# A change to a kernel

A Trainium2 kernel in Tile. Each change is traced through the code before it is run; then its result is given, and at the end why.

## The inputs

From the reference program:

~~~python
D_MODEL = 1024
BATCH = 1
SEQ = 256
DEPTH = 2
HEAD_DIM = 64
N_HEADS_MOBA = 4
N_HEADS_FOX = 4
N_HEADS_MLA = 4
N_HEADS_DIL = 4
W_MOBA = N_HEADS_MOBA * HEAD_DIM
W_FOX = N_HEADS_FOX * HEAD_DIM
W_DIL = N_HEADS_DIL * HEAD_DIM
MOBA_BLOCK = 256
MOBA_TOPK = 3
MOBA_Q_CHUNK = 64
Q_BLOCK = 128
MLA_Q_RANK = 192
MLA_KV_RANK = 128
MLA_NOPE_DIM = 64
MLA_ROPE_DIM = 32
MLA_V_DIM = 64
MLA_Q_UP = N_HEADS_MLA * (MLA_NOPE_DIM + MLA_ROPE_DIM)
MLA_KV_UP = N_HEADS_MLA * (MLA_NOPE_DIM + MLA_V_DIM)
W_MLA = N_HEADS_MLA * MLA_V_DIM
DILATED_CONFIGS = ((128, 1), (512, 4), (2048, 16))
ROPE_THETA = 10000.0
RMS_EPS = 1e-6
D_FF = -(-8 * D_MODEL // (3 * 256)) * 256
IN_SIZES = (3 * W_MOBA, 3 * W_FOX, N_HEADS_FOX, MLA_Q_RANK, MLA_KV_RANK, MLA_ROPE_DIM, 3 * W_DIL)
D_IN = 3 * W_MOBA + 3 * W_FOX + N_HEADS_FOX + MLA_Q_RANK + MLA_KV_RANK + MLA_ROPE_DIM + 3 * W_DIL
MIX_WIDTH = W_MOBA + W_FOX + W_MLA + W_DIL
CHUNK = 64
D_FF_2 = 2816
CONV_W = D_MODEL
CONV_K = 3
def setup_inputs(seed=0):
    out = dict(first_inputs(seed))
    for name, value in second_inputs(seed + 1).items():
        if name != "x":
            out[name + "_2"] = value
    return out
def setup_inputs(seed=0):
    import zlib
    import numpy as np
    out = dict(_drawn_inputs(seed))
    spreads = {}
    factors = {'g_mla_q': 8.0,
     'g_mla_kv': 5.022,
     'ffn1_post_2': 3.288,
     'b_gate_2': 26.604,
     'b_pool_group_2': 8.0,
     'pool_scale_2': 2.949,
     'ffn2_pre_2': 2.682,
     'ffn2_post_2': 3.986}
    for name, (base, spread) in spreads.items():
        noise = np.random.default_rng([zlib.crc32(name.encode()), seed]).standard_normal(out[name].shape)
        drawn = base * np.exp(spread * noise) if base else spread * noise
        out[name] = __import__('jax').numpy.asarray(drawn.astype(out[name].dtype))
    for name, factor in factors.items():
        out[name] = (out[name] * factor).astype(out[name].dtype)
    return out
~~~

## The kernel

This version passes the check below. Parts that the changes do not touch are left out, as marked.

~~~python
import heapq
import math
from collections import deque
from contextlib import ExitStack
import numpy as np
import concourse.bass as bass
import concourse.tile as tile
from concourse import mybir
from concourse._compat import with_exitstack
F32 = mybir.dt.float32
F32R = mybir.dt.float32r
BF16 = mybir.dt.bfloat16
I32 = mybir.dt.int32
AF = mybir.ActivationFunctionType
OP = mybir.AluOpType
P = 128
D = 1024
# ... lines 18 to 20 left out
DEPTH = 2
EPS = 1e-6
NEG = -1.0e30
TWO_PI = 2.0 * math.pi
C1 = 6.28125
# ... lines 26 to 38 stand in the diff
        self.done = False
        self.ready = 0.0
class Clock:
    def __init__(self):
        self.T = 0.0
        self.eng = {"a": 0.0, "d": 0.0, "p": 0.0}
        self.heap = []
# ... lines 46 to 51 stand in the diff
        return t
    def spawn(self, gen, at=0.0):
        t = Task(gen)
        self.push(t, at)
        return t
# ... lines 57 to 59 left out
    def run_next(self):
        at, _, t = heapq.heappop(self.heap)
        self.T = max(self.T, at)
        was, self.inside = self.inside, True
        try:
            self.push(t, next(t.gen))
        except StopIteration as e:
            t.done = True
            t.ready = e.value if e.value is not None else self.T
        self.inside = was
    def tick(self):
        if self.inside:
            return
        while self.heap and self.heap[0][0] <= self.T:
            self.run_next()
        self.bg()
    def wait(self, t):
        assert not self.inside
        while not t.done:
            self.run_next()
            self.bg()
        self.T = max(self.T, t.ready)
    def until(self, *tasks):
        for t in tasks:
            while not t.done:
# ... lines 85 to 88 left out
class Slots:
    def __init__(self, clk, tiles):
        self.clk = clk
        self.free = deque((t, 0.0) for t in tiles)
    def get(self):
        while not self.free:
            yield self.clk.T + 0.25
        t, at = self.free.popleft()
        if at > self.clk.T:
            yield at
        return t
    def take(self):
        while not self.free:
            self.clk.run_next()
        t, at = self.free.popleft()
        return t
# ... lines 105 to 111 stand in the diff
    one = ctx.enter_context(tc.tile_pool(name="one", bufs=1))
    smp = ctx.enter_context(tc.tile_pool(name="smp", bufs=1))
# ... lines 114 to 123 stand in the diff
    hL = [hXL[:, :, h * P:(h + 1) * P] for h in range(2)]
    mhalf = one.tile([P, 1], F32, name="mhalf")
# ... lines 126 to 132 stand in the diff
        smn[0] += 1
        return smt[smn[0] % len(smt)][:, :n]
    def row_ap(i, n):
        return bass.AP(tensor=rows.tensor, offset=rows.offset + i * D, ap=[[0, P], [1, n]])
    def load_row(tag, i):
        nc.sync.dma_start(grow[tag], row_ap(i, D))
    def later(at, f, *a):
        def g():
            f(*a)
            return
            yield
        return ck.spawn(g(), at)
    def act(o, i, f, n, dep=0.0, **kw):
        nc.scalar.activation(o, i, f, **kw)
        return ck.use("a", 0.08 + 0.00084 * n + (0.09 if "accum_out" in kw else 0.0), dep + LAT)
    def dve(n, dep=0.0, fast=False):
        return ck.use("d", 0.1 + (0.00055 if fast else 0.00105) * n, dep + LAT)
    def pe(cost):
        ck.T += cost
    def tr(o, i):
        nc.tensor.transpose(o, i, ident)
        pe(0.11)
# ... lines 155 to 165 left out
        ck.tick()
    wslots = deque((one.tile([P, 1024], F32R, name=f"wh{i}"), one.tile([P, 1024], F32R, name=f"wl{i}"))
# ... lines 168 to 177 stand in the diff
            st["dma"] += 1
    def split():
        H, L = wslots.popleft()
# ... lines 181 to 187 stand in the diff
        st["split"] += 1
        issue()
# ... lines 190 to 196 stand in the diff
    ck.bg = background
    def unit():
        i = st["use"]
        while i not in split_out:
            if wslots:
                split()
            else:
                assert ck.heap, "no room for weights"
# ... lines 205 to 214 stand in the diff
        if len(parts) == 2:
            nc.vector.scalar_tensor_tensor(ms, parts[0], eps, parts[1], op0=OP.add, op1=OP.add)
        else:
            nc.vector.tensor_scalar(ms, parts[0], eps, None, op0=OP.add)
        t = dve(1, dep)
        r = small() if out is None else out
        nc.gpsimd.tensor_tensor(r, ms, mhalf, op=OP.pow)
        return r, ck.use("p", 0.46, t + LAT)
    def sumsq(src, scale, dep=0.0):
        n = src.shape[-1]
        a = small()
        return a, act(junk[:, :n], src, AF.Square, n, dep, scale=scale, accum_out=a)
    def evac_split(src, dH, dL, n, dep=0.0):
        t = act(dH, src, AF.Copy, n, dep)
# ... lines 229 to 247 stand in the diff
        xx = xt[h]
# ... lines 249 to 263 stand in the diff
                b = yield from scr.get()
                nc.vector.tensor_scalar(b, xx[:, i * 512:(i + 1) * 512], r, None, op0=OP.mult)
                hs.append((b, dve(512, tt, fast=True)))
# ... lines 267 to 276 stand in the diff
        for i in range(2):
            a, t = sumsq(y[i], c / 32, ck.T)
            ss.append(a)
            b = yield from scr.get()
# ... lines 281 to 283 left out
            yg.append(b)
        r, t = rstd(ss, max(t, t2), c * c * EPS)
        yield t - 0.3
        xd = []
        for i in range(2):
            s = slice(i * 512, (i + 1) * 512)
            nc.vector.scalar_tensor_tensor(xt[h][:, s], yg[i], r, xt[h][:, s], op0=OP.mult, op1=OP.add)
            t = dve(560, t)
            xd.append(t)
# ... lines 293 to 311 stand in the diff
        return b
    def ffn(n_, half, nxt, fp):
        t0 = ck.T
        later(t0 + 25, load_row, "gpost", n_)
        ss_ = Slots(ck, [fp.tile([P, 256], F32, name=f"s{i}") for i in range(2)])
        fs_ = Slots(ck, [fp.tile([P, 256], F32, name=f"f{i}") for i in range(3)])
        ft_ = [Slots(ck, [(fp.tile([P, 2, P], F32R, name=f"fH{h}{i}"), fp.tile([P, 2, P], F32R, name=f"fL{h}{i}"))
# ... lines 319 to 324 stand in the diff
            nc.vector.scalar_tensor_tensor(f, b[:, 256:], r2[n_][h], s, op0=OP.mult, op1=OP.mult)
            t = dve(256, t)
# ... lines 327 to 329 left out
            k = yield from banks.get()
            for i in range(2):
                tr(k[:, i * P:(i + 1) * P], f[:, i * P:(i + 1) * P])
            fs_.put(f, ck.T)
            fT[c, h] = yield from ft_[h].get()
            t = evac_split(k[:, :256].rearrange("p (a t) -> p a t", a=2), fT[c, h][0], fT[c, h][1], 256, ck.T)
            banks.put(k, t)
# ... lines 337 to 349 stand in the diff
                if h == 1:
                    done(u)
            fT[c, h] = ck.spawn(fchain(c, h, b), ck.T)
            chains[c, h] = fT[c, h]
# ... lines 354 to 360 stand in the diff
            fH, fL = fT[c, h]
            last_c = c == NCH - 1
            seq = [(n, k) for n in range(2) for k in range(2)] if last_c else [(n, k) for k in range(2) for n in range(2)]
            for n, k in seq:
                H, L, _ = dW[c][k]
                w = slice(n * 512, (n + 1) * 512)
                mm3(yacc[h][n], fH[:, k, :], fL[:, k, :], H[:, w], L[:, w],
                    c == 0 and k == 0, last_c and k == 1)
                if h == 1 and n == 1:
                    done(dW[c][k])
# ... lines 371 to 376 left out
        for f, c, h in order:
            f(c, h)
# ... lines 379 to 405 stand in the diff
        u0 = yield from scr.get()
        t = t0[:, :w].rearrange("p (n a d) -> p n a d", n=n, a=2)
        u = u0[:, :w].rearrange("p (n a d) -> p n a d", n=n, a=2)
        cb = tab[:, 0].rearrange("p (o a) d -> p o a d", o=1).to_broadcast([P, n, 2, d])
        nc.vector.tensor_mul(t, src, cb)
        dve(w, dep)
        for a in range(2):
            sb = tab[:, 1, a:a + 1, :].to_broadcast([P, n, d])
            nc.vector.tensor_mul(u[:, :, a, :], src[:, :, 1 - a, :], sb)
# ... lines 415 to 417 left out
        scr.put(t0, e2)
        scr.put(u0, e2)
        return e, e2
    def block1(n_, l, ap, tabs, nxt):
# ... lines 422 to 428 stand in the diff
        lgs = Slots(ck, [ap.tile([P, 512], F32, name=f"lg{i}") for i in range(2)])
        pts = Slots(ck, [ap.tile([P, 512], F32, name=f"pt{i}") for i in range(3)])
# ... lines 431 to 433 left out
        later(ck.T + 40, load_row, "gpost", n_)
        V, tk = {}, {}
        ATT = mybir.AxisListType.X
        def group(grp, h, q, k, scale, mask, PT, deps):
# ... lines 438 to 440 left out
            sp = yield from banks.get()
# ... lines 442 to 445 left out
            lg = yield from lgs.get()
# ... lines 447 to 550 left out
        def mlachain(h, b):
# ... lines 552 to 571 left out
            for a, t in ((rq, t1), (rk, t2)):
# ... lines 573 to 575 left out
                nc.gpsimd.tensor_tensor(o, a, mhalf, op=OP.pow)
                t = ck.use("p", 0.46, t + LAT)
                nc.gpsimd.tensor_tensor(o, o, r2[n_][h], op=OP.mult)
                sc.append((o, ck.use("p", 0.3, t)))
            (rq, t1), (rk, t2) = sc
            z = yield from zs.get()
            nc.vector.scalar_tensor_tensor(z[:, :192], b[:, 4:196], rq, gq[:, :192], op0=OP.mult, op1=OP.mult)
            dve(192, t1)
            nc.vector.scalar_tensor_tensor(z[:, 192:320], b[:, 196:324], rk, gq[:, 192:320], op0=OP.mult, op1=OP.mult)
# ... lines 585 to 587 left out
            tb = yield from banks.get()
            tr(tb[:, 0:P], z[:, 0:P])
            tr(tb[:, P:2 * P], z[:, 192:320])
            tr(tb[:64, 2 * P:3 * P], z[:, P:192])
# ... lines 592 to 596 left out
            t = evac_split(t3[:64, 2], cH[:64, 2], cL[:64, 2], 128)
# ... lines 598 to 623 stand in the diff
            tk["am", h] = ck.spawn(attend(0, h, qm, km, vget("m"), 0.125, cau, True,
# ... lines 625 to 627 left out
        def cumchain():
            yield from ck.until(tk["mla", 0], tk["mla", 1])
            ct = yield from banks.get()
            nc.tensor.matmul(ct[:, 0:4], cs[:, CST_U:CST_U + P], lf[0], start=True, stop=True)
            nc.tensor.matmul(ct[:, 4:8], cs[:, CST_U + P:CST_U + S], lf[0], start=True, stop=False)
            nc.tensor.matmul(ct[:, 4:8], cs[:, CST_U:CST_U + P], lf[1], start=False, stop=True)
            pe(0.2)
            t = act(cum, ct[:, :8].rearrange("p (h n) -> p h n", h=2), AF.Copy, 8, ck.T, scale=-8.0)
            banks.put(ct, t)
            return t
        tcum = ck.spawn(cumchain(), ck.T)
        def headchain(h, z, T, n):
            tb = yield from banks.get()
            for k in range(4):
                tr(tb[:n, k * P:(k + 1) * P], z[:, k * n:(k + 1) * n])
            t = act(T[:n, :, h * P:(h + 1) * P], tb[:n].rearrange("p (a t) -> p a t", a=4), AF.Copy, 512, ck.T)
            banks.put(tb, t)
            return t
        def foxchain(h, b, Tq, Tk):
            b4 = b.rearrange("p (a n d) -> p a n d", a=2, n=4)
            zz = []
            for a in range(2):
                z = yield from zs.get()
                z3 = z[:, :260].rearrange("p (n d) -> p n d", n=4)
                t = act(z3[:, :, :64], b4[:, a], AF.Copy, 256, ck.T, scale=r2[n_][h])
# ... lines 653 to 658 left out
                zz.append((z, t))
            banks.put(b, t)
            for (z, t), T in zip(zz, (Tq, Tk)):
                yield t + 0.1
# ... lines 663 to 674 stand in the diff
                                          lambda hd, n, T=Tk: T[:65, hd, :n], vget("f"), 0.125, cau, False,
                                          [tk["f", i] for i in range(h + 1)], [tk["vv", i] for i in range(h + 1)], ff),
                                   ck.T + 2 * h)
        def upchain(h, b, b2, Tq, Tk):
            z = yield from zs.get()
            z3 = z[:, :384].rearrange("p (n d) -> p n d", n=4)
            b3 = b[:, :384].rearrange("p (n d) -> p n d", n=4)
            act(z3[:, :, :64], b3[:, :, :64], AF.Copy, 256, ck.T)
            e, t1 = yield from rope(z3[:, :, 64:].rearrange("p n (a d) -> p n a d", a=2),
                                    b3[:, :, 64:].rearrange("p n (a d) -> p n a d", a=2), t32[h], 4, 16, ck.T)
            banks.put(b, e)
            z2 = yield from zs.get()
            z4 = z2[:, :384].rearrange("p (n d) -> p n d", n=4)
            b4 = b2.rearrange("p (n a d) -> p n a d", n=4, a=2)
            t2 = act(z4[:, :, :64], b4[:, :, 0, :], AF.Copy, 256, ck.T)
# ... lines 690 to 692 left out
            t3 = act(t.rearrange("p (n d) -> p n d", n=4), b4[:, :, 1, :], AF.Copy, 256)
# ... lines 694 to 700 left out
        uq, uk = unit(), unit()
        Tq2, Tk2 = qks.take(), qks.take()
        for h in range(2):
            ck.wait(tk["mla", h])
# ... lines 705 to 710 left out
            tk["u", h] = ck.spawn(upchain(h, b, b2, Tq2, Tk2), ck.T)
        done(uq, uk)
        fu = fin2(Tq2, Tk2)
        for h in range(2):
            tk["au", h] = ck.spawn(attend(4, h, lambda hd, hh: Tq2[:96, hd, hh * P:(hh + 1) * P],
# ... lines 716 to 732 stand in the diff
            tk["ad", h] = ck.spawn(attend(6, h, qd, kd, vget("d"), 0.125, dil, True,
                                          [tk["dq", i] for i in range(h + 1)], [tk["dv", i] for i in range(h + 1)], fd),
                                   ck.T + 2 * h)
        W = {}
        for h in range(2):
            y = [banks.take(), banks.take()]
            for k0, nm in ((0, "am"), (2, "af"), (4, "au"), (6, "ad")):
                ck.wait(tk[nm, h])
                for n in range(2):
                    if h == 0:
                        W[n, k0] = unit()
                    H, L, _ = W[n, k0]
                    for k in range(2):
                        w = slice(k * 512, (k + 1) * 512)
                        mm3(y[n], mH[h][:, k0 + k, :], mL[h][:, k0 + k, :], H[:, w], L[:, w],
                            k0 + k == 0, k0 + k == 7)
                    if h == 1:
                        done(W[n, k0])
            hready[h] = ck.spawn(boundary(h, y, False, nxt), ck.T)
    def block2(n_, l, ap, nxt):
# ... lines 753 to 756 left out
        later(ck.T + 40, load_row, "gpost", n_)
        bs = ap.tile([P, 8], F32, name="bs")
        nc.gpsimd.tensor_tensor(bs, ft[:, 32:40], ft[:, 24:32], op=OP.mult)
# ... lines 760 to 765 left out
        PB = [ap.tile([P, 2, S + 16], F32, name=f"PB{i}") for i in range(3)]
# ... lines 767 to 777 left out
        W = {}
# ... lines 779 to 788 stand in the diff
            for m in range(2):
                o = b[:, m * S:(m + 1) * S]
                for k in range(8):
                    H, L, _ = W2[k // 4]
                    w = slice((k % 4) * 256 + m * P, (k % 4) * 256 + (m + 1) * P)
                    mm3f(o, H[:, w], L[:, w], hXH[:, k, :], hXL[:, k, :], k == 0, k == 7)
# ... lines 795 to 797 left out
        def cchain(b):
            s = yield from scr.get()
            t = act(s, b, AF.Copy, 512, ck.T)
# ... lines 801 to 803 left out
        def uchain(jj, b, tc_):
# ... lines 805 to 808 left out
            scr.put(cS, t)
# ... lines 810 to 813 left out
            for m in range(2):
                j = 2 * jj + m
                t = act(y3[:, m, :], u[:, m, 0:S], AF.Copy, S, t, scale=ft[:, j:j + 1])
            yield t
            for m in range(2):
                j = 2 * jj + m
                for k in (1, 2):
                    nc.vector.scalar_tensor_tensor(y3[:, m, :], u[:, m, k:k + S], ft[:, k * 8 + j:k * 8 + j + 1],
                                                   y3[:, m, :], op0=OP.mult, op1=OP.add)
# ... lines 823 to 825 left out
        def bchain(jj, b, tu):
# ... lines 827 to 833 left out
            scr.put(y, t)
            return t
# ... lines 836 to 856 stand in the diff
            act(PB[0][:, :, 16:], two(b), AF.Copy, 512, ck.T)
# ... lines 858 to 860 left out
            src, lo = PB[0], 0
            for k in range(g + 1):
# ... lines 863 to 865 left out
                nc.vector.tensor_add(dst[:, :, lo:], src[:, :, lo:], src[:, :, lo - sh:S + 16 - sh])
                t = dve(512, t)
                src = dst
            w = 2 << g
            nc.vector.tensor_mul(src[:, :, 16:16 + w], src[:, :, 16:16 + w],
                                 cs[:, CST_IC + 16 * g:CST_IC + 16 * g + w].rearrange("p (o t) -> p o t", o=1)
                                 .to_broadcast([P, 2, w]))
            d = yield from scr.get()
            nc.vector.scalar_tensor_tensor(two(d), src[:, :, 16:], 1.0 / w, PB[0][:, :, 16:],
                                           op0=OP.mult, op1=OP.subtract)
            t = dve(540, t)
            pbs.put(k0, t)
            dH, dL = yield from ds_.get()
            t = act(dH, two(d), AF.Copy, 512, t)
            nc.vector.tensor_sub(dL, two(d), dH)
            t = dve(512, t)
            scr.put(d, t)
            dT[g] = (dH, dL)
            return t
        def group(g, tp):
            yield from ck.until(tp)
            b = yield from banks.get()
            dH, dL = dT[g]
            H, L, _ = wg[g // 2]
            for m in range(2):
                o = b[:, m * S:(m + 1) * S]
                for k in range(2):
                    w = slice((g % 2) * 512 + k * 256 + m * P, (g % 2) * 512 + k * 256 + (m + 1) * P)
# ... lines 894 to 900 stand in the diff
                t = act(z[:, m * S:(m + 1) * S], b[:, m * S:(m + 1) * S], AF.Identity, S, ck.T,
                        scale=ft[:, 24 + j:25 + j], bias=bs[:, j:j + 1])
            banks.put(b, t)
            t = evac_split(two(z), hXH[:, 2 * g:2 * g + 2, :], hXL[:, 2 * g:2 * g + 2, :], 512, t)
            scr.put(z, t)
            return t
        def tproj(W4, h, XH, XL):
            b = banks.take()
            for k in range(8):
                H, L, _ = W4[k // 2]
                w = slice((k % 2) * 512, (k % 2 + 1) * 512)
                mm3(b, XH[:, k, h * P:(h + 1) * P], XL[:, k, h * P:(h + 1) * P], H[:, w], L[:, w], k == 0, k == 7)
            return b
        def yachain(n, h, b):
# ... lines 915 to 918 left out
            return t
# ... lines 920 to 939 stand in the diff
            s = slice(n * 512, (n + 1) * 512)
            m = yield from scr.get()
# ... lines 942 to 947 left out
            tb = yield from banks.get()
            for k in range(4):
                tr(tb[:, k * P:(k + 1) * P], m[:, k * P:(k + 1) * P])
            scr.put(m, ck.T)
# ... lines 952 to 954 left out
            banks.put(tb, t)
# ... lines 956 to 972 stand in the diff
                    w = slice((k % 2) * 512, (k % 2 + 1) * 512)
                    s = slice(h * P, (h + 1) * P)
                    mm3(y[n], tH[:, k, s], tL[:, k, s], H[:, w], L[:, w], k == 0, k == 7)
                    if h == 1 and k % 2:
                        done(W[n][k // 2])
            hready[h] = ck.spawn(boundary(h, y, False, nxt), ck.T)
# ... lines 979 to 983 left out
    subs = subs[:nsub]
    nu = 0
    def add(n):
        nonlocal nu
        for _ in range(n):
            plan.append([(wu[nu // 2][:, (nu % 2) * 1024:(nu % 2 + 1) * 1024], P, 0, 1024)])
            nu += 1
    for kind, l, _ in subs:
        if kind == "f":
            add(66)
        elif kind == "b2":
            add(74)
        else:
            for i in range(4):
                plan.append([(wm[l, i], P, 0, 712)])
            add(4 + 4 + 4)
# ... lines 1000 to 1019 stand in the diff
                ffn(i, half, nexts[i + 1], ap)
            elif kind == "b1":
                block1(i, l, ap, tabs, nexts[i + 1])
            else:
                block2(i, l, ap, nexts[i + 1])
    for h in range(2):
        ck.wait(hready[h])
# ... lines 1027 to 1029 left out
def _layout(i):
    f = {k: np.ascontiguousarray(v) for k, v in i.items()}
    units = []
    def full(w, n):
        t = _kt(w)
        for c in range(w.shape[1] // n):
            kk = 1024 // n
            for a in range(t.shape[1] // kk):
                units.append(t[:, a * kk:(a + 1) * kk, c * n:(c + 1) * n].reshape(P, 1024))
# ... lines 1039 to 1080 left out
    wu = np.empty((len(units) // 2, P, 2048), np.float32)
    for n, u in enumerate(units):
        wu[n // 2, :, (n % 2) * 1024:(n % 2 + 1) * 1024] = u
    wm = np.stack([_kt(np.ascontiguousarray(f["w_in"][l][:, 1536:1892])).reshape(P, 4, 712).transpose(1, 0, 2)
                   for l in range(DEPTH)])
    rows = np.zeros((ROW_BG + 4, D), np.float32)
# ... lines 1087 to 1090 left out
    gfeat = np.empty((P, 80), np.float32)
    for i, (a, b) in enumerate(pairs):
        gfeat[:, 8 * i:8 * i + 8] = a.reshape(8, P).T
        rows[i] = b
    for l in range(DEPTH):
        rows[ROW_G + l, :192] = f["g_mla_q"][l]
        rows[ROW_G + l, 192:320] = f["g_mla_kv"][l]
        rows[ROW_G + l, 320:324] = f["b_forget"][l]
        rows[ROW_BG + 2 * l:ROW_BG + 2 * l + 2] = f["b_gate_2"][l].reshape(2, D)
    feat = np.zeros((DEPTH, P, 48), np.float32)
    for l in range(DEPTH):
        for k in range(3):
# ... lines 1103 to 1114 stand in the diff
    d = t - s
    m = ((d >= 0) & (d <= 128)).astype(int) + ((d >= 0) & (d % 4 == 0)) + ((d >= 0) & (d % 16 == 0))
    lm = np.where(m > 0, 8.0 * np.log(np.maximum(m, 1)), NEG)
    c[:, CST_DIL:CST_DIL + S] = lm[P:]
    u = (np.arange(S)[:, None] <= np.arange(S)[None, :]).astype(np.float32)
# ... lines 1120 to 1130 stand in the diff
    from concourse.bass_utils import run_bass_kernel_spmd as _run
    nc = _bacc.Bacc("TRN2", target_bir_lowering=False, num_devices=1)
    arrays, args = {}, {}
    for name, a in _layout({k: np.asarray(v) for k, v in inputs.items()}).items():
        arrays[f"in_{name}_dram"] = a
        args[name] = nc.dram_tensor(f"in_{name}_dram", a.shape, mybir.dt.from_np(a.dtype), kind="ExternalInput").ap()
    out = nc.dram_tensor("out_0_dram", (1, S, D), F32, kind="ExternalOutput").ap()
    with _tile.TileContext(nc) as tc:
        body(tc, out=out, **args)
    r = _run(nc, [arrays], core_ids=[0])
    return r.results[0]["out_0_dram"]
~~~

## The check

Each version is built for the chip and then run in the instruction-level simulator with its race detector on. The run must end, and the outputs must be finite and agree with the reference within bounds. A version can fail by a data race, a semaphore race, a deadlock, NaN or inf, wrong values, a read of memory that it has not written, or a refusal by the build. The simulator fills memory that was never written with NaN and refuses most reads of bytes that still belong to an earlier tile. Tile gives a tile its slot at its first write; tiles of one tag take their slots in the order in which the code first writes them, while other ready work may be reordered; a deadlock over slots is found when the kernel is built. The race detector takes semaphore waits and drains, with what follows from them, as order. Queue order serves between TensorE's matmuls and transposes, except in the row-tile case below; on another engine it does not order a compute instruction's write after an earlier compute instruction's read, whatever the distance. It also counts as data races, when nothing orders them, two engines on one PSUM bank and 32-partition quadrant, reads included; two matmuls from different row tiles of one tiling mode into one bank and quadrant; and two Pool instructions in which different Q7 cores both read or both write the same 16 partitions, the cores being counted from each operand's start partition. A wait on an engine's compute instruction covers its earlier compute instructions. Most reads of SBUF or PSUM bytes last written under another tensor's name are refused, padding included.

## Change 1, to the kernel above

~~~diff
--- before.py
+++ after.py
@@ -26,13 +26,15 @@
 C2 = float(np.float32(int((TWO_PI - C1) * 2 ** 20) / 2 ** 20))
 C3 = float(np.float32(TWO_PI - C1 - C2))
 MAGIC = 12582912.0
-CST_ID, CST_CAU, CST_DIL, CST_U, CST_FR, CST_IC = 0, 128, 256, 512, 768, 816
-CST_N = 880
+CST_CAU, CST_DIL, CST_U, CST_IC = 0, 128, 384, 640
+CST_N = 704
 ROW_G = 10
 ROW_BG = 12
 NSLOT = 9
 NRAW = 5
+START = (5.5, 6.5, 8.5, 9.5, 10.5)
 LAT = 0.1
+SL = (3.0, 1.2, 0.1)
 class Task:
     def __init__(self, gen):
         self.gen = gen
@@ -46,6 +48,7 @@
         self.n = 0
         self.inside = False
         self.bg = None
+        self.urgent = 0
     def use(self, e, cost, dep=0.0):
         t = max(self.eng[e], dep, self.T) + cost
         self.eng[e] = t
@@ -105,7 +108,7 @@
     def put(self, t, at=0.0):
         self.free.append((t, at))
 @with_exitstack
-def body(ctx, tc, x, positions, wu, wm, wq_up, wkv_up, rows, feat, gfeat, cst, out, nsub=99):
+def body(ctx, tc, x, positions, wu, wm, wq_up, wkv_up, rows, feat, gfeat, cst, cid, out, nsub=99):
     nc = tc.nc
     ctx.enter_context(tc.manual_schedule())
     ck = Clock()
@@ -114,10 +117,11 @@
     psp = ctx.enter_context(tc.tile_pool(name="psp", bufs=1, space=bass.MemoryType.PSUM))
     xt = [one.tile([P, D], F32, name=f"x{h}") for h in range(2)]
     cs = one.tile([P, CST_N], F32, name="cs")
+    idt = one.tile([P, 176], F32, name="idt")
     grow = {"gpost": one.tile([P, D], F32, name="gpost")}
     gfe = one.tile([P, 80], F32, name="gfe")
     r2 = [[one.tile([P, 1], F32, name=f"r{i}_{h}") for h in range(2)] for i in range(10)]
-    hfirst = [0.0, 0.0]
+    hpart, r2t = {}, {}
     hXH = one.tile([P, 8, S], F32R, name="hXH")
     hXL = one.tile([P, 8, S], F32R, name="hXL")
     hH = [hXH[:, :, h * P:(h + 1) * P] for h in range(2)]
@@ -126,7 +130,7 @@
     banks = Slots(ck, [psp.tile([P, 512], F32, name=f"bank{i}") for i in range(8)])
     scr = Slots(ck, [one.tile([P, 512], F32, name=f"scr{i}") for i in range(6)])
     junk = one.tile([P, 512], BF16, name="junk")
-    ident = cs[:, CST_ID:CST_ID + P]
+    ident = idt[:, :P]
     smt = [smp.tile([P, 8], F32, name=f"sm{i}") for i in range(48)]
     smn = [0]
     def small(n=1):
@@ -168,10 +172,10 @@
                    for i in range(NSLOT))
     rawt = [one.tile([P, 1024], F32, name=f"raw{i}") for i in range(NRAW)]
     plan = []
-    st = {"dma": 0, "split": 0, "use": 0, "t0": 7.0}
+    st = {"dma": 0, "split": 0, "use": 0}
     split_out = {}
-    def issue():
-        while st["dma"] < len(plan) and st["dma"] < st["split"] + NRAW:
+    def issue(most=10 ** 6):
+        while st["dma"] < min(len(plan), most, st["split"] + NRAW):
             raw = rawt[st["dma"] % NRAW]
             for src, pp, a, b in plan[st["dma"]]:
                 nc.sync.dma_start(raw[:pp, a:b], src)
@@ -181,7 +185,7 @@
         i = st["split"]
         raw = rawt[i % NRAW]
         for _, pp, a, b in plan[i]:
-            th = act(H[:pp, a:b], raw[:pp, a:b], AF.Copy, b - a, st["t0"])
+            th = act(H[:pp, a:b], raw[:pp, a:b], AF.Copy, b - a, START[i] if i < 5 else 0.0)
             nc.vector.tensor_sub(L[:pp, a:b], raw[:pp, a:b], H[:pp, a:b])
             t = dve(b - a, th)
         split_out[i] = (H, L, t)
@@ -190,7 +194,7 @@
     def background():
         while wslots and st["split"] < st["dma"]:
             ahead = st["split"] - st["use"]
-            slack = 0.8 if ahead < 2 else 0.1 if ahead < 6 else -0.3
+            slack = SL[0] if ahead < 2 else SL[1] if ahead < 4 or not ck.urgent else SL[2]
             if max(ck.eng["d"], ck.eng["a"]) > ck.T + slack:
                 break
             split()
@@ -205,10 +209,19 @@
                 ck.run_next()
         st["use"] += 1
         u = split_out.pop(i)
+        ck.T = max(ck.T, u[2])
         return u
+    class Units:
+        def __init__(self, n):
+            self.n, self.got = n, []
+        def __getitem__(self, i):
+            while len(self.got) <= i:
+                self.got.append(unit())
+            return self.got[i]
     def done(*us):
-        for H, L, _ in us:
-            wslots.append((H, L))
+        for u in us:
+            for H, L, _ in (u.got if isinstance(u, Units) else [u]):
+                wslots.append((H, L))
         ck.tick()
     def rstd(parts, dep, eps=EPS, out=None):
         ms = small()
@@ -229,19 +242,23 @@
         nc.vector.tensor_sub(dL, src, dH)
         return dve(n, t)
     def hidden(h, i, src, g):
-        k = yield from banks.get()
+        kb = []
+        for j in range(2):
+            kb.append((yield from banks.get()))
         for j in range(4):
-            tr(k[:, j * P:(j + 1) * P], src[:, j * P:(j + 1) * P])
-        t0 = ck.T
+            tr(kb[j % 2][:, j * P:(j + 1) * P], src[:, j * P:(j + 1) * P])
+        t0, first = ck.T, None
         for j in range(4):
-            kt = 4 * i + j
+            kt, k = 4 * i + j, kb[j % 2]
             s = slice(j * P, (j + 1) * P)
-            t = act(hH[h][:, kt, :], k[:, s], AF.Copy, P + 110, t0, scale=g[:, kt:kt + 1])
+            t = act(hH[h][:, kt, :], k[:, s], AF.Copy, P + 50, t0, scale=g[:, kt:kt + 1])
             nc.vector.scalar_tensor_tensor(hL[h][:, kt, :], k[:, s], g[:, kt:kt + 1], hH[h][:, kt, :],
                                            op0=OP.mult, op1=OP.subtract)
             t = dve(P + 40, t)
-        banks.put(k, t)
-        return t
+            first = first or t
+        for k in kb:
+            banks.put(k, t)
+        return first
     def pre_norm(h, nxt, xdone):
         n, defer = nxt
         g = gfe[:, 8 * n:8 * n + 8]
@@ -249,15 +266,15 @@
         if defer:
             for i in range(2):
                 yield xdone[i] + LAT
-                t = yield from hidden(h, i, xx[:, i * 512:(i + 1) * 512], g)
-                if i == 0:
-                    hfirst[h] = t
+                hpart[n, h, i] = yield from hidden(h, i, xx[:, i * 512:(i + 1) * 512], g)
+            yield ck.T + 1.5
         ss, tt = [], 0.0
         for i in range(2):
             a, tt = sumsq(xx[:, i * 512:(i + 1) * 512], 1.0 / 32, xdone[i])
             ss.append(a)
         yield tt
         r, tt = rstd(ss, tt, out=r2[n][h])
+        r2t[n, h] = tt
         if not defer:
             hs = []
             for i in range(2):
@@ -267,10 +284,11 @@
             for i in range(2):
                 b, t = hs[i]
                 yield t + LAT
-                t = yield from hidden(h, i, b, g)
-                scr.put(b, t)
-        return t
+                hpart[n, h, i] = yield from hidden(h, i, b, g)
+                scr.put(b, ck.T)
+        return ck.T
     def boundary(h, y, half, nxt):
+        ck.urgent += 1
         c = 2.0 if half else 1.0
         g = grow["gpost"]
         ss, yg = [], []
@@ -293,19 +311,28 @@
             scr.put(yg[i], t)
             if nxt is None:
                 nc.sync.dma_start(out[0, h * P:(h + 1) * P, s], xt[h][:, s])
-        if nxt is None:
-            return t
-        return (yield from pre_norm(h, nxt, xd))
+        if nxt is not None:
+            t = yield from pre_norm(h, nxt, xd)
+        ck.urgent -= 1
+        return t
     hready = [None, None]
-    def need(h):
-        ck.wait(hready[h])
-    def proj(h, W, n, per):
-        need(h)
+    def need(n, h, k):
+        while (n, h, k // 4) not in hpart:
+            ck.run_next()
+        if k % 4 == 0:
+            ck.T = max(ck.T, hpart[n, h, k // 4])
+    def scaled(n, h):
+        while (n, h) not in r2t:
+            yield ck.T + 0.25
+        if r2t[n, h] > ck.T + 0.3:
+            yield r2t[n, h] - 0.3
+    def proj(n_, h, W, n, per):
         b = banks.take()
         kk = 0
-        for u in W:
-            H, L, _ = u
+        for u in range(8 // per):
+            H, L, _ = W[u]
             for k in range(per):
+                need(n_, h, kk)
                 w = slice(k * n, (k + 1) * n)
                 mm3(b[:, :n], hH[h][:, kk, :], hL[h][:, kk, :], H[:, w], L[:, w], kk == 0, kk == 7)
                 kk += 1
@@ -319,6 +346,7 @@
                           for i in range(3)]) for h in range(2)]
         fT, gW, dW, yacc = {}, {}, {}, {}
         def fchain(c, h, b):
+            yield from scaled(n_, h)
             s = yield from ss_.get()
             t = act(s, b[:, :256], AF.Silu, 256, ck.T, scale=r2[n_][h])
             f = yield from fs_.get()
@@ -337,13 +365,14 @@
             return t
         def gate_up(c, h):
             if c not in gW:
-                gW[c] = [unit() for _ in range(4)]
-            need(h)
+                gW[c] = Units(4)
             b = banks.take()
             kk = 0
-            for u in gW[c]:
+            for i in range(4):
+                u = gW[c][i]
                 H, L, _ = u
                 for k in range(2):
+                    need(n_, h, kk)
                     w = slice(k * 512, (k + 1) * 512)
                     mm3(b, hH[h][:, kk, :], hL[h][:, kk, :], H[:, w], L[:, w], kk == 0, kk == 7)
                     kk += 1
@@ -354,7 +383,7 @@
         chains = {}
         def down(c, h):
             if c not in dW:
-                dW[c] = [unit(), unit()]
+                dW[c] = Units(2)
             if h not in yacc:
                 yacc[h] = [banks.take(), banks.take()]
             ck.wait(chains[c, h])
@@ -379,27 +408,25 @@
             if f is down and c == NCH - 1:
                 hready[h] = ck.spawn(boundary(h, yacc[h], half, nxt), ck.T)
     def rope_tables(ap, tabs):
-        for h in range(2):
-            pi = ap.tile([P, 1], I32, name=f"pi{h}")
-            nc.sync.dma_start(pi, positions[0, h * P:(h + 1) * P].rearrange("(p o) -> p o", o=1))
-            pf = small()
-            nc.vector.tensor_copy(pf, pi)
-            ang = ap.tile([P, 48], F32, name=f"ang{h}")
-            nc.vector.tensor_scalar(ang, cs[:, CST_FR:CST_FR + 48], pf, None, op0=OP.mult)
-            kf = ap.tile([P, 48], F32, name=f"kf{h}")
-            nc.vector.tensor_scalar(kf, ang, 1.0 / TWO_PI, MAGIC, op0=OP.mult, op1=OP.add)
-            nc.vector.tensor_scalar(kf, kf, MAGIC, None, op0=OP.subtract)
-            for c in (C1, C2, C3):
-                nc.vector.scalar_tensor_tensor(ang, kf, -c, ang, op0=OP.mult, op1=OP.add)
-            nc.vector.tensor_scalar(ang, ang, math.pi, -math.pi, op0=OP.min, op1=OP.max)
-            nc.vector.tensor_scalar(kf, ang, -1.0, None, op0=OP.mult)
-            nc.vector.tensor_tensor(kf, kf, ang, op=OP.max)
-            nc.vector.tensor_scalar(kf, kf, -1.0, math.pi / 2, op0=OP.mult, op1=OP.add)
-            t = tabs[h]
-            nc.scalar.activation(t[:, 0, 0, :], kf, AF.Sin)
-            nc.vector.tensor_copy(t[:, 0, 1, :], t[:, 0, 0, :])
-            nc.scalar.activation(t[:, 1, 1, :], ang, AF.Sin)
-            nc.vector.tensor_scalar(t[:, 1, 0, :], t[:, 1, 1, :], -1.0, None, op0=OP.mult)
+        pi = ap.tile([P, 2], I32, name="pi")
+        nc.sync.dma_start(pi, positions[0, :].rearrange("(h p) -> p h", h=2))
+        pf = ap.tile([P, 2], F32, name="pf")
+        nc.vector.tensor_copy(pf, pi)
+        ang = ap.tile([P, 2, 48], F32, name="ang")
+        kf = ap.tile([P, 2, 48], F32, name="kf")
+        for h in range(2):
+            nc.vector.tensor_scalar(ang[:, h], idt[:, P:P + 48], pf[:, h:h + 1], None, op0=OP.mult)
+        nc.vector.tensor_scalar(kf, ang, 1.0 / TWO_PI, MAGIC, op0=OP.mult, op1=OP.add)
+        nc.vector.tensor_scalar(kf, kf, MAGIC, None, op0=OP.subtract)
+        for c in (C1, C2, C3):
+            nc.vector.scalar_tensor_tensor(ang, kf, -c, ang, op0=OP.mult, op1=OP.add)
+        nc.vector.tensor_scalar(ang, ang, math.pi, -math.pi, op0=OP.min, op1=OP.max)
+        nc.vector.scalar_tensor_tensor(kf, ang, -1.0, ang, op0=OP.mult, op1=OP.max)
+        nc.vector.tensor_scalar(kf, kf, -1.0, math.pi / 2, op0=OP.mult, op1=OP.add)
+        for i in range(2):
+            nc.scalar.activation(tabs[:, 0, :, i, :], kf, AF.Sin)
+        nc.scalar.activation(tabs[:, 1, :, 1, :], ang, AF.Sin)
+        nc.vector.tensor_scalar(tabs[:, 1, :, 0, :], tabs[:, 1, :, 1, :], -1.0, None, op0=OP.mult)
     def rope(dst, src, tab, n, d, dep):
         w = 2 * n * d
         t0 = yield from scr.get()
@@ -422,7 +449,7 @@
         tabr = [ap.tile([P, 2, 2, 48], F32, name=f"tabr{h}") for h in range(2)]
         t64r = [t[:, :, :, :32] for t in tabr]
         t32r = [t[:, :, :, 32:] for t in tabr]
-        t32 = [t[:, :, :, 32:] for t in tabs]
+        t32 = [tabs[:, :, h, :, 32:] for h in range(2)]
         mH = [ap.tile([P, 8, P], F32R, name=f"mH{h}") for h in range(2)]
         mL = [ap.tile([P, 8, P], F32R, name=f"mL{h}") for h in range(2)]
         zs = Slots(ck, [ap.tile([P, 512], F32, name=f"z{i}") for i in range(2)])
@@ -598,26 +625,26 @@
             banks.put(tb, t)
             cqT[h] = (cH, cL)
             return t
-        Wm = [unit() for _ in range(4)]
-        Wq = [unit() for _ in range(4)]
+        Wm = Units(4)
+        Wq = Units(4)
         Tm = qks.take()
         for h in range(2):
-            need(h)
-            nc.vector.tensor_scalar(tabr[h], tabs[h], r2[n_][h], None, op0=OP.mult)
+            b = proj(n_, h, Wm, 356, 2)
+            while (n_, h) not in r2t:
+                ck.run_next()
+            nc.vector.tensor_scalar(tabr[h], tabs[:, :, h], r2[n_][h], None, op0=OP.mult)
             dve(192, 0.0, fast=True)
-            b = proj(h, Wm, 356, 2)
             tk["mla", h] = ck.spawn(mlachain(h, b), ck.T)
-            if h == 1:
-                done(*Wm)
-            b = proj(h, Wq, 512, 2)
+        done(Wm)
+        for h in range(2):
+            b = proj(n_, h, Wq, 512, 2)
             tk["mq", h] = ck.spawn(qkchain(h, b, Tm), ck.T)
-            if h == 1:
-                done(*Wq)
-        W = [unit() for _ in range(4)]
-        for h in range(2):
-            b = proj(h, W, 512, 2)
+        done(Wq)
+        W = Units(4)
+        for h in range(2):
+            b = proj(n_, h, W, 512, 2)
             tk["vv", h] = ck.spawn(vchain(h, b, 512, "mf"), ck.T)
-        done(*W)
+        done(W)
         qm, km = getters(Tm)
         fm = fin2(Tm)
         for h in range(2):
@@ -663,12 +690,12 @@
                 t = yield from headchain(h, z, T, 65)
                 zs.put(z, ck.T)
             return t
-        W = [unit() for _ in range(4)]
+        W = Units(4)
         Tq, Tk = qks.take(), qks.take()
         for h in range(2):
-            b = proj(h, W, 512, 2)
+            b = proj(n_, h, W, 512, 2)
             tk["f", h] = ck.spawn(foxchain(h, b, Tq, Tk), ck.T)
-        done(*W)
+        done(W)
         ff = fin2(Tq, Tk)
         for h in range(2):
             tk["af", h] = ck.spawn(attend(2, h, lambda hd, hh, T=Tq: T[:65, hd, hh * P:(hh + 1) * P],
@@ -716,17 +743,17 @@
                                           lambda hd, n: Tk2[:96, hd, :n], vget("c"), 96 ** -0.5, cau, False,
                                           [tk["u", i] for i in range(h + 1)], [tk["u", i] for i in range(h + 1)], fu),
                                    ck.T + 2 * h)
-        W = [unit() for _ in range(4)]
+        W = Units(4)
         Td = qks.take()
         for h in range(2):
-            b = proj(h, W, 512, 2)
+            b = proj(n_, h, W, 512, 2)
             tk["dq", h] = ck.spawn(qkchain(h, b, Td), ck.T)
-        done(*W)
-        W = [unit() for _ in range(2)]
-        for h in range(2):
-            b = proj(h, W, 256, 4)
+        done(W)
+        W = Units(2)
+        for h in range(2):
+            b = proj(n_, h, W, 256, 4)
             tk["dv", h] = ck.spawn(vchain(h, b, 256, "d"), ck.T)
-        done(*W)
+        done(W)
         qd, kd = getters(Td)
         fd = fin2(Td)
         for h in range(2):
@@ -779,10 +806,10 @@
         tg = {}
         for c, h in ((0, 0), (1, 0), (0, 1), (1, 1), (2, 0), (2, 1), (3, 0), (3, 1)):
             if h == 0:
-                W[c] = [unit() for _ in range(4)]
-            b = proj(h, W[c], 512, 2)
+                W[c] = Units(4)
+            b = proj(n_, h, W[c], 512, 2)
             if h == 1:
-                done(*W[c])
+                done(W[c])
             tg[c, h] = ck.spawn(gatechain(c, h, b), ck.T)
         def fproj(W2):
             b = banks.take()
@@ -836,21 +863,22 @@
         hold = {}
         ta = []
         for jj in range(4):
-            W2 = [unit(), unit()]
+            W2 = Units(2)
             b = fproj(W2)
-            done(*W2)
+            done(W2)
             t1 = ck.spawn(cchain(b), ck.T)
-            W2 = [unit(), unit()]
+            W2 = Units(2)
             b = fproj(W2)
-            done(*W2)
+            done(W2)
             ck.wait(t1)
             cS = hold["c"]
             t2 = ck.spawn(uchain(jj, b, t1), ck.T)
-            W2 = [unit(), unit()]
+            W2 = Units(2)
             b = fproj(W2)
-            done(*W2)
+            done(W2)
             ta.append(ck.spawn(bchain(jj, b, t2), ck.T))
-        wg = [unit(), unit()]
+        wg = Units(2)
+        wg[1]
         dT = {}
         def poolchain(g, b):
             k0 = yield from pbs.get()
@@ -894,7 +922,7 @@
                     mm3f(o, H[:, w], L[:, w], dH[:, k, :], dL[:, k, :], k == 0, k == 1)
             ds_.put((dH, dL), ck.T)
             if g == 3:
-                done(*wg)
+                done(wg)
             z = yield from scr.get()
             for m in range(2):
                 j = 2 * g + m
@@ -920,20 +948,20 @@
             yield
         tp, tgr, ya = [], [], []
         for g in range(4):
-            W2 = [unit(), unit()]
+            W2 = Units(2)
             b = fproj(W2)
-            done(*W2)
+            done(W2)
             tp.append(ck.spawn(poolchain(g, b), ck.T))
         for g in range(4):
             tgr.append(ck.spawn(group(g, tp[g]), ck.T))
         for t in ta:
             ck.wait(t)
         for n in range(2):
-            W4 = [unit() for _ in range(4)]
+            W4 = Units(4)
             for h in range(2):
                 b = tproj(W4, h, tH, tL)
                 ya.append(ck.spawn(yachain(n, h, b), ck.T))
-            done(*W4)
+            done(W4)
         for t in tgr:
             ck.wait(t)
         def mchain(n, h, b):
@@ -956,17 +984,17 @@
             return t
         tm = {}
         for n in range(2):
-            W4 = [unit() for _ in range(4)]
+            W4 = Units(4)
             for h in range(2):
                 b = tproj(W4, h, hXH, hXL)
                 tm[n, h] = ck.spawn(mchain(n, h, b), ck.T)
-            done(*W4)
+            done(W4)
         W = {}
         for h in range(2):
             y = [banks.take(), banks.take()]
             for n in range(2):
                 if h == 0:
-                    W[n] = [unit() for _ in range(4)]
+                    W[n] = Units(4)
                 for k in range(8):
                     ck.wait(tm[k // 4, h])
                     H, L, _ = W[n][k // 2]
@@ -1000,20 +1028,21 @@
             plan.append([(wq_up[l, :P], P, 0, 384), (wq_up[l, P:], 64, 384, 768)])
             plan.append([(wkv_up[l], P, 0, 512)])
             add(4 + 2 + 8)
-    for h in range(2):
-        for i in range(2):
-            nc.sync.dma_start(xt[h][:, i * 512:(i + 1) * 512], x[0, h * P:(h + 1) * P, i * 512:(i + 1) * 512])
-        if h == 0:
-            nc.sync.dma_start(cs, cst)
-            nc.sync.dma_start(gfe, gfeat)
-            issue()
+    ctab = ctx.enter_context(tc.tile_pool(name="ctab", bufs=1))
+    tabs = ctab.tile([P, 2, 2, 2, 48], F32, name="tabs")
+    nc.sync.dma_start(idt, cid)
+    for i in range(2):
+        nc.sync.dma_start(xt[0][:, i * 512:(i + 1) * 512], x[0, 0:P, i * 512:(i + 1) * 512])
+    nc.scalar.dma_start(gfe, gfeat)
     nc.vector.memset(mhalf, -0.5)
-    ctab = ctx.enter_context(tc.tile_pool(name="ctab", bufs=1))
-    tabs = [ctab.tile([P, 2, 2, 48], F32, name=f"tab{h}") for h in range(2)]
+    rope_tables(ctab, tabs)
+    issue(2)
+    nc.sync.dma_start(xt[1], x[0, P:, :])
+    issue()
+    nc.scalar.dma_start(cs, cst)
     nexts = [(i, kind != "b2") for i, (kind, _, _) in enumerate(subs)] + [None]
     for h in range(2):
-        hready[h] = ck.spawn(pre_norm(h, nexts[0], [4.0 + 3 * h, 5.0 + 3 * h]), 4.0)
-    later(9.0, rope_tables, ctab, tabs)
+        hready[h] = ck.spawn(pre_norm(h, nexts[0], [4.0 + 4 * h, 4.8 + 4 * h]), 4.0)
     for i, (kind, l, half) in enumerate(subs):
         with tc.tile_pool(name=f"ph{i}", bufs=1) as ap:
             if kind == "f":
@@ -1103,12 +1132,12 @@
             feat[l, :, 8 * k:8 * k + 8] = f["conv_w_2"][l, k].reshape(8, P).T
         feat[l, :, 24:32] = f["pool_scale_2"][l].reshape(8, P).T
         feat[l, :, 32:40] = f["b_pool_group_2"][l].reshape(8, P).T
+    cst, cid = _constants()
     return dict(x=f["x"], positions=f["positions"], wu=wu, wm=np.ascontiguousarray(wm),
-                wq_up=f["w_mla_q_up"], wkv_up=f["w_mla_kv_up"], rows=rows, feat=feat, gfeat=gfeat, cst=_constants())
+                wq_up=f["w_mla_q_up"], wkv_up=f["w_mla_kv_up"], rows=rows, feat=feat, gfeat=gfeat, cst=cst, cid=cid)
 def _constants():
     c = np.zeros((P, CST_N), np.float32)
     i = np.arange(P)
-    c[:, CST_ID:CST_ID + P] = np.eye(P)
     c[:, CST_CAU:CST_CAU + P] = np.where(i[None, :] <= i[:, None], 0.0, NEG)
     t = np.arange(S)[:, None]
     s = np.arange(S)[None, :]
@@ -1120,11 +1149,11 @@
     c[:, CST_U:CST_U + S] = u[:P]
     fr = np.concatenate([np.float32(10000.0) ** (-np.arange(0, n, 2, dtype=np.float32) / np.float32(n))
                          for n in (64, 32)])
-    c[:, CST_FR:CST_FR + 48] = fr[None]
+    idt = np.concatenate([np.eye(P, dtype=np.float32), np.tile(fr[None], (P, 1))], axis=1)
     for g in range(4):
         w = 2 << g
         c[:, CST_IC + 16 * g:CST_IC + 16 * g + w] = (w / np.arange(1, w + 1, dtype=np.float32))[None]
-    return c
+    return c, np.ascontiguousarray(idt)
 def kernel(**inputs):
     import concourse.bacc as _bacc
     import concourse.tile as _tile
~~~

### Trace

1. The hunks in order.
 - Constants: `CST_ID` and `CST_FR` go, `CST_N = 704`, `START` and `SL` are new.
 - Clock: `urgent`.
 - `body`: argument `cid`, tile `idt` [P,176], dicts `hpart`, `r2t`; `ident = idt[:, :P]`.
 - `issue(most)`, `split`, `background`: planner times and a cap on DMAs.
 - `unit`, `Units`, `done`: weights taken lazily.
 - `hidden`: two banks, returns the first time.
 - `pre_norm`, `boundary`, `need`, `scaled`, `proj`: finer waits on the hidden state and `r2`.
 - `ffn`: `scaled` in `fchain`, `Units`, `need` per k.
 - `rope_tables`: both halves at once, `tabs` [P,2,2,2,48].
 - `block1`: `Wm` for both halves, then `Wq`. `block2`: `Units` throughout.
 - Startup DMAs reordered, two on the ACT queue; `rope_tables` called directly.
 - `_layout`, `_constants`: two arrays.

2. Constant offsets. CAU is 0..128, DIL 128..384, U 384..640, IC 640..704. The last IC write is 640+48 to 640+48+16 = 704, equal to `CST_N`. `cumchain` reads `CST_U:CST_U + P` and `CST_U + P:CST_U + S`, that is 384..512 and 512..640. `idt` is 128 identity columns plus 32+16 = 48 frequencies = 176, and `_constants` concatenates exactly these. `cid` is a key of `_layout` and an argument of `body`. Closed.

3. Space. `cs` loses 176 columns and `idt` has 176, so the pool is level. `tabs` is 2·2·2·48·4 = 1536 bytes, as the two old tables. `ang` and `kf` are 384 bytes each, as the old pairs. Growth is negligible.

4. Does every startup reader follow its writer? `nc.sync.dma_start(idt, cid)` is first; x half 0 follows; `gfe` goes on the ACT queue; then `rope_tables` reads `idt[:, P:P + 48]`. `cs` is loaded before any task runs, since tasks run only from `ck.wait`, `tick` or `need`. `xt[1]` is loaded whole before `pre_norm(1)` is spawned. Plain loads from SP and ACT are both hardware-DGE DMAs in the Trainium skill's DMA page; neither transposes, so the stream rule does not arise. `issue(2)` loads raw 0 and 1, `issue()` loads 2 to 4, with `split` still 0. Could the queues wait in a ring? The ACT queue runs `gfe`, the Sin work, then `cs`; the Sin work waits for VectorE, which waits for `idt` and `pi` on SP. SP waits for no data from ACT there. No cycle.

5. Rope operands. `positions[0, :].rearrange("(h p) -> p h", h=2)` gives [128,2] with element p + 128h, so column h is half h. Its last dim is strided; the DMA page prices this as one descriptor per element, 256 in all, far below 65,535, so it is slow but within that limit. `pf[:, h:h + 1]` is a [P,1] F32 scalar. `scalar_tensor_tensor(kf, ang, -1.0, ang, mult, max)` is max(-ang, ang) = |ang|, equal to the two removed lines. Cosine goes to `tabs[:, 0, :, i, :]` for i = 0, 1; sine to `[:, 1, :, 1, :]`, and its negative to i = 0. All are [P,2,48] against [P,2,48]. `tabs[:, :, h]` is [P,2,2,48], matching `tabr[h]`; `tabs[:, :, h, :, 32:]` is [P,2,2,16], as the old `t32`. Every element of `tabs` is written before `block1`. Closed.

6. Does lazy taking alter the order of units, hence values? `unit()` hands out `st["use"]` in sequence.
 - `gate_up(c, first h)` indexes 0,1,2,3, so all four are taken within that call; `down` reaches k=0 then k=1, in the last-chunk order too.
 - `block1`: old order is Wm 4, Wq 4, W 4. The new loops finish both halves of `Wm` before `Wq` starts, so the same sequence results. Fox 4, `uq, uk`, 4, 2, 8 follow, as the plan appends them.
 - `block2`: c=0 and c=1 are each first met at h=0 and take 4 in turn; 16 + 24 + 2 + 8 + 8 + 8 + 8 = 74, which is `add(74)`. `wg[1]` forces both group units before the pool units, so no task calls `unit()`.
 - The final loop takes W[0] wholly, then W[1], at h=0.
 The sequence is unchanged.

7. Can weight slots run out? A slot that is not held by the main stream is free or carries a unit at or past `st["use"]`, so a lock needs nine held. Lazy taking holds no more than the eager form at each point: `block1` drops from 8 to 4 in its opening; the last loop of `block2` reaches 8. `done(u)` on a tuple and `done(W)` on a `Units` are told apart by `isinstance`; `gate_up` frees its units singly and never frees `gW[c]` again. No double release.

8. Hidden state: is a matmul issued before its operand is written? `need(n, h, k)` runs tasks until `hpart[n, h, k // 4]` exists. It is stored after `hidden` returns, and after its last `yield` `hidden` issues all transposes, copies and subtractions. So kk=0 waits for part 0, kk=3 uses it still, kk=4 waits for part 1. The returned `first` is only a planner time; the dependency on j=3's `hL` is tracked by Tile. `fproj` has no `need`, yet it follows the gate loop, whose `proj` calls have covered both halves and all eight kt.

9. `r2` is the riskier read, since the wait for `hready` has gone. `fchain` begins with `yield from scaled(n_, h)`, which leaves only once `r2t[n, h]` exists, set after `rstd(..., out=r2[n][h])` was issued. In `block1` the main stream loops on `r2t` before writing `tabr[h]` and before spawning `mlachain`; `Wq`, V and fox chains come after both halves. For a sub with `defer` false, the scale is already in `hs`. Closed by those loops.

10. `hidden` on PSUM. j=0,2 use `kb[0]` and j=1,3 use `kb[1]`, for writes and reads alike; columns s match. ACT on `kb[0]` at j=2 could meet VectorE at j=0 on that bank: question of a collision. Tile serializes same-bank pairs of engines within one tensor, so the waits are made. VectorE has one PSUM tensor input there, the other being `hH` in SBUF. A start flag clears only its own bank (PSUM page), and a `proj` group left open during `need` owns its bank alone. No clobber.

11. Holding one bank while wanting another: could `banks.get()` spin for ever? After an FFN, y takes 2+2, `proj` takes 1, leaving 3, so `hidden` of half 0 finds two; the boundary's release of y lies in omitted lines. At `block1`'s end y1 holds 2 while attention tasks use banks; their body is partly omitted. At `block2`'s end, y0, y1 and two mix chains reach 8 only if each chain holds both b and tb. Nothing printed forms a ring, though the omitted holds keep this open as a small risk.

12. WAR by issue order. The row `gpost` is reloaded at `t0 + 25` or `+ 40`; the earlier boundary's reads come shortly after its spawn, near t0, and the heap runs by time. The next sub's `hidden` for half 0 writes only half 0 of `hXH` while half 1's matmuls read y operands elsewhere. Pools `ph{i}` close with only `boundary` alive, which uses `one` tiles. `ck.urgent` and `SL` change planning only. The omitted lines may name `hfirst`; nothing printed reads it.

13. Weighing: no fault was found on a certain path. The riskiest new access is the read of `r2[n_][h]` with the full wait removed, closed by `scaled` and the `r2t` loop; next is the two-bank hold, resting partly on unseen lines. The forecast is a pass, with a bank deadlock the leading alternative.

Verdict before the run: it passes the check (chance of passing: 84 in 100).

### Result

The version passed the check.

## Why change 1 passed

A near version read memory that it had not written, or went out of bounds:

~~~text
RuntimeError: Attempt to read data for sbuf tensor tab0_195 (id: 112) accessed memory that's uninitialized
~~~

From that version to this one (the hunks that bear on the fault; 11 others are left out):

~~~diff
--- before.py
+++ after.py
@@ -630,16 +630,15 @@
         Tm = qks.take()
         for h in range(2):
+            b = proj(n_, h, Wm, 356, 2)
             while (n_, h) not in r2t:
                 ck.run_next()
-            nc.vector.tensor_scalar(tabr[h], tabs[h], r2[n_][h], None, op0=OP.mult)
+            nc.vector.tensor_scalar(tabr[h], tabs[:, :, h], r2[n_][h], None, op0=OP.mult)
             dve(192, 0.0, fast=True)
-            b = proj(n_, h, Wm, 356, 2)
             tk["mla", h] = ck.spawn(mlachain(h, b), ck.T)
-            if h == 1:
-                done(Wm)
+        done(Wm)
+        for h in range(2):
             b = proj(n_, h, Wq, 512, 2)
             tk["mq", h] = ck.spawn(qkchain(h, b, Tm), ck.T)
-            if h == 1:
-                done(Wq)
+        done(Wq)
         W = Units(4)
         for h in range(2):
@@ -1029,18 +1029,19 @@
             plan.append([(wkv_up[l], P, 0, 512)])
             add(4 + 2 + 8)
-    for h in range(2):
-        for i in range(2):
-            nc.sync.dma_start(xt[h][:, i * 512:(i + 1) * 512], x[0, h * P:(h + 1) * P, i * 512:(i + 1) * 512])
-        if h == 0:
-            nc.sync.dma_start(cs, cst)
-            nc.sync.dma_start(gfe, gfeat)
-            issue()
+    ctab = ctx.enter_context(tc.tile_pool(name="ctab", bufs=1))
+    tabs = ctab.tile([P, 2, 2, 2, 48], F32, name="tabs")
+    nc.sync.dma_start(idt, cid)
+    for i in range(2):
+        nc.sync.dma_start(xt[0][:, i * 512:(i + 1) * 512], x[0, 0:P, i * 512:(i + 1) * 512])
+    nc.scalar.dma_start(gfe, gfeat)
     nc.vector.memset(mhalf, -0.5)
-    ctab = ctx.enter_context(tc.tile_pool(name="ctab", bufs=1))
-    tabs = [ctab.tile([P, 2, 2, 48], F32, name=f"tab{h}") for h in range(2)]
+    rope_tables(ctab, tabs)
+    issue(2)
+    nc.sync.dma_start(xt[1], x[0, P:, :])
+    issue()
+    nc.scalar.dma_start(cs, cst)
     nexts = [(i, kind != "b2") for i, (kind, _, _) in enumerate(subs)] + [None]
     for h in range(2):
-        hready[h] = ck.spawn(pre_norm(h, nexts[0], [4.0 + 3 * h, 5.0 + 3 * h]), 4.0)
-    later(9.0, rope_tables, ctab, tabs)
+        hready[h] = ck.spawn(pre_norm(h, nexts[0], [4.0 + 4 * h, 4.8 + 4 * h]), 4.0)
     for i, (kind, l, half) in enumerate(subs):
         with tc.tile_pool(name=f"ph{i}", bufs=1) as ap:
~~~

The easiest place to break was the first read of the rope table in `block1`, now that the full wait on `hready` is gone. `rope_tables(ctab, tabs)` is called at startup, before any task is spawned, so its writes are traced before `nc.vector.tensor_scalar(tabr[h], tabs[:, :, h], r2[n_][h], None, op0=OP.mult)`.

The near version put that writer in the planner's heap, `later(9.0, rope_tables, ctab, tabs)`. Its reader waited only for `while (n_, h) not in r2t`, and `run_next` pops by planned time. `pre_norm` for half 0 starts at 4.0 with `xdone` 4.0 and 5.0, so by the planner's estimates `r2t` can be set before 9.0. The read of `tabs[0]` is then traced before its writer, matching the message's `tab0`. The reading line is likely, and it needs `block1` to be the first sub; the list of subs is left out.

The kernel before the change had the same `later(9.0, ...)`. There, eight eager `unit()` calls split weights from `t0` 7.0. Four copies of 712 columns at about 0.68 each and four of 1024 at about 0.94 each put the planner's ScalarE time near 13.6 before `need(h)`, so the `yield tt` of `pre_norm` fell past 9.0 and the 9.0 task ran first.

The rule, a table's writer must be traced before its reader, comes from the code and the message.

On a chip. No chip run of this version is shown, and a pass in the simulator leaves that open.

The trace in hindsight. The forecast was right. Step 5 decided it with "Every element of `tabs` is written before `block1`", which is true, but it did not say that the old `later(9.0, ...)` was the danger once `need` no longer waits on `hready`; the trace ranked `r2` as riskiest instead.

Step 4 is false in "tasks run only from `ck.wait`, `tick` or `need`": `run_next` is also called in `take`, in `unit` and in the `r2t` loop. Its conclusion stands, since none of these comes before the load of `cs`.

Step 11 rested on left-out lines for bank holds, and step 12 guessed the boundary's timing and left `hfirst` open. The pass settles these for the simulator's build and run.

To carry over. When a change replaces a wait on a whole task with waits on single results, check each other buffer whose writer is a task queued by planned time, and confirm that the writer is traced before its first reader.
